# A change to a kernel

A Trainium2 kernel in Tile for eight cores. Each change is traced through the code before it is run; then its result is given, and at the end why.

## The inputs

From the reference program:

~~~python
D_MODEL = 1024
BATCH = 1
SEQ = 512
DEPTH = 2
N_A_LAYERS = DEPTH // 2
N_B_LAYERS = DEPTH - N_A_LAYERS
D_SSM = D_MODEL
SSM_GROUP = 16
N_GROUPS = D_SSM // SSM_GROUP
STATE = 64
N_HEADS = 16
HEAD_DIM = 64
D_ATT = N_HEADS * HEAD_DIM
D_FF = 2816
CONV_W = 3
Q_BLOCK = 128
EPS = 1e-6
DT_MIN = 1e-3
DT_MAX = 1e-1
kernel_name = "yoco_s5_stickbreaking_convffn"
_drawn_inputs = setup_float32
def setup_float32(seed: int = 0) -> dict:
    key = jax.random.key(0)
    ks = jax.random.split(key, 24)
    f32 = jnp.float32
    nrm = lambda k, shape, s: jax.random.normal(k, shape, f32) * s
    n_idx = jnp.arange(STATE, dtype=f32)
    return {
        "x": jax.random.normal(ks[0], (BATCH, SEQ, D_MODEL), f32),
        "norm_mix": 1.0 + nrm(ks[1], (DEPTH, D_MODEL), 0.02),
        "norm_ffn": 1.0 + nrm(ks[2], (DEPTH, D_MODEL), 0.02),
        "norm_kv": 1.0 + nrm(ks[3], (D_MODEL,), 0.02),
        "norm_final": 1.0 + nrm(ks[4], (D_MODEL,), 0.02),
        "ssm_w_in": nrm(ks[5], (N_A_LAYERS, D_MODEL, D_SSM), D_MODEL ** -0.5),
        "ssm_a_re": -0.5 * jnp.exp(nrm(ks[6], (N_A_LAYERS, N_GROUPS, STATE), 0.05)),
        "ssm_a_im": math.pi * n_idx + nrm(ks[7], (N_A_LAYERS, N_GROUPS, STATE), 0.01),
        "ssm_log_dt": jax.random.uniform(ks[8], (N_A_LAYERS, N_GROUPS), f32,
                                         minval=math.log(DT_MIN), maxval=math.log(DT_MAX)),
        "ssm_b_re": nrm(ks[9], (N_A_LAYERS, N_GROUPS, STATE, SSM_GROUP), (2 * SSM_GROUP) ** -0.5),
        "ssm_b_im": nrm(ks[10], (N_A_LAYERS, N_GROUPS, STATE, SSM_GROUP), (2 * SSM_GROUP) ** -0.5),
        "ssm_c_re": nrm(ks[11], (N_A_LAYERS, N_GROUPS, SSM_GROUP, STATE), (2 * STATE) ** -0.5),
        "ssm_c_im": nrm(ks[12], (N_A_LAYERS, N_GROUPS, SSM_GROUP, STATE), (2 * STATE) ** -0.5),
        "ssm_d": nrm(ks[13], (N_A_LAYERS, N_GROUPS, SSM_GROUP), 1.0),
        "ssm_w_glu": nrm(ks[14], (N_A_LAYERS, D_SSM, 2 * D_MODEL), D_SSM ** -0.5),
        "kv_w": nrm(ks[15], (D_MODEL, 2 * D_ATT), D_MODEL ** -0.5),
        "attn_w_q": nrm(ks[16], (N_B_LAYERS, D_MODEL, D_ATT), D_MODEL ** -0.5),
        "attn_w_o": nrm(ks[17], (N_B_LAYERS, D_ATT, D_MODEL), D_ATT ** -0.5),
        "ffn_w_up": nrm(ks[18], (DEPTH, D_MODEL, 2 * D_FF), D_MODEL ** -0.5),
        "ffn_conv_w": nrm(ks[19], (DEPTH, CONV_W, 1, D_FF), CONV_W ** -0.5),
        "ffn_conv_b": nrm(ks[20], (DEPTH, D_FF), 0.01),
        "ffn_w_down": nrm(ks[21], (DEPTH, D_FF, D_MODEL), D_FF ** -0.5),
    }
def setup_float32(seed=0):
    import zlib
    import numpy as np
    out = dict(_drawn_inputs(seed))
    spreads = {}
    factors = {'norm_mix': 5.397,
     'norm_ffn': 2.792,
     'norm_kv': 5.365,
     'norm_final': 2.871,
     'ssm_a_re': 8.0,
     'ssm_b_re': 3.203,
     'ssm_b_im': 3.168,
     'ssm_c_re': 3.215,
     'ssm_c_im': 3.161,
     'ffn_conv_b': 8.0}
    for name, (base, spread) in spreads.items():
        noise = np.random.default_rng([zlib.crc32(name.encode()), seed]).standard_normal(out[name].shape)
        drawn = base * np.exp(spread * noise) if base else spread * noise
        out[name] = __import__('jax').numpy.asarray(drawn.astype(out[name].dtype))
    for name, factor in factors.items():
        out[name] = (out[name] * factor).astype(out[name].dtype)
    return out
def setup_inputs():
    return {k: jnp.asarray(v).astype(jnp.bfloat16) for k, v in setup_float32(0).items()}
~~~

## The kernel

This version passes the check below. Parts that the changes do not touch are left out, as marked.

~~~python
import math
from contextlib import ExitStack
import numpy as np
import concourse.bass as bass
from concourse import mybir
G8 = [list(range(8))]
ACT = mybir.ActivationFunctionType
ALU = mybir.AluOpType
BF = mybir.dt.bfloat16
F32 = mybir.dt.float32
HF = mybir.dt.float16
AX8 = ("core_a", "core_b", "hbm")
TWO_PI = 6.2831845
MAGIC = 12582912.0
def input_shard_spec():
    return {
        "ssm_w_in": (None, None, AX8),
        "ssm_a_re": (None, AX8, None),
        "ssm_a_im": (None, AX8, None),
        "ssm_log_dt": (None, AX8),
        "ssm_b_re": (None, AX8, None, None),
        "ssm_b_im": (None, AX8, None, None),
# ... lines 23 to 30 left out
def _consts():
    p = np.arange(128)
    ident = np.eye(128)
    bmask = (p[:, None] // 16 == p[None, :] // 16).astype(np.float32)
# ... lines 35 to 44 left out
    kv = np.tile(np.arange(9)[None, :], (128, 1))
    cv = np.tile((8 * np.arange(64))[None, :], (128, 1))
# ... lines 47 to 52 left out
def kernel(tc, ins, outs):
# ... lines 54 to 58 left out
    NF = f32_np.shape[1]
    pid = nc.sync.partition_id()
    with tc.sbuf_pool(name="sb", bufs=1) as sb:
        def T(shape, dt, name, tag=None, bufs=1):
            if tag is None:
                return sb.tile(shape, dt, name=name)
            return sb.tile(shape, dt, name=name, tag=tag, bufs=bufs)
        ET = mybir.EngineType
        cur = [None, None]
        stack = ExitStack()
        def scratch(name, engines=()):
            stack.close()
            if name:
                cur[0] = stack.enter_context(tc.sbuf_pool(name=name, bufs=1, reuse_waits="tile"))
                cur[1] = stack.enter_context(tc.psum_pool(name="p" + name, bufs=1, reuse_waits="tile"))
                stack.enter_context(tc.manual_schedule(engines=set(engines)))
        scratch("sc1", (ET.Pool, ET.SP, ET.PE, ET.DVE, ET.Activation))
        def S(shape, dt, name, tag=None, bufs=1):
            if tag is None:
                return cur[0].tile(shape, dt, name=name)
            return cur[0].tile(shape, dt, name=name, tag=tag, bufs=bufs)
        def PS(tag, shape=(128, 512), dt=F32, bufs=None):
            return cur[1].tile(list(shape), dt, name=tag, tag=tag, bufs=bufs or {"mm": 6, "acc": 2, "tr": 2, "b4": 1}[tag])
        V, A, P, TE, SY = nc.vector, nc.scalar, nc.gpsimd, nc.tensor, nc.sync
        cf = T([128, NF], F32, "cf")
# ... lines 84 to 86 left out
        rowsA, rowsN, rowsB = T([16, 128], BF, "rowsA"), T([16, 128], BF, "rowsN"), T([24, 128], BF, "rowsB")
        bst = T([128, 2, 8, 16], BF, "bst")
        cnat = T([128, 192], BF, "cnat")
        win = T([128, 8, 128], BF, "win")
        dcol = T([128, 1], BF, "dcol")
        crow = T([8, 352], BF, "crow")
        wglu = T([128, 8, 2048], BF, "wglu")
        xr = [T([128, 256], BF, f"xr{h}") for h in range(2)]
# ... lines 95 to 99 left out
        gfin = T([128, 256], BF, "gfin")
        warm = T([128, 1], F32, "warm")
        V.memset(warm[:], 0.0)
        CA = [S([128, 9, 4, 48], HF, f"CA{i}") for i in range(2)]
        mm_ = [S([128, 8, 64], HF, f"m{i}") for i in range(2)]
        rho = S([128, 8, 32], F32, "rho")
        V.memset(rho[:, :, 0:1], 0.0)
        for i in range(2):
            V.memset(CA[i][:, :, :, 16:32], 0.0)
            V.memset(mm_[i][:, :, 0:1], 0.0)
        A.dma_start(out=rowsA[0:8, :], in_=ins["ssm_a_re"][0].unsqueeze(1).to_broadcast([8, 2, 64]))
        A.dma_start(out=rowsA[8:16, :], in_=ins["ssm_a_im"][0].unsqueeze(1).to_broadcast([8, 2, 64]))
        A.activation(warm[:], warm[:], ACT.Exp)
        P.dma_start(out=cb[:, 0:384], in_=b16_d[:, 0:384])
        P.dma_start(out=ldt[:], in_=ins["ssm_log_dt"][:, :].to_broadcast([128, 8]))
        for h in range(2):
            SY.dma_start(out=x0[32 * h:32 * h + 32, :], in_=ins["x"][0, bass.ds(pid * 32 + 256 * h, 32), :])
        P.dma_start(out=cf[:, 0:79], in_=f32_d[:, 0:79])
        P.dma_start(out=rowsN[:], in_=ins["norm_mix"].rearrange("l (k c) -> (l k) c", c=128))
        bre = ins["ssm_b_re"][0].rearrange("g p h -> p g h")
        bim = ins["ssm_b_im"][0].rearrange("g p h -> p g h")
        P.dma_start(out=cnat[:, 0:64], in_=ins["ssm_c_re"][0].rearrange("g h p -> (g h) p"))
        P.dma_start(out=cnat[:, 64:128], in_=ins["ssm_c_im"][0].rearrange("g h p -> (g h) p"))
        SY.dma_start(out=bst[0:64, 0], in_=bre)
        SY.dma_start(out=bst[64:128, 0], in_=bim)
        SY.dma_start(out=bst[0:64, 1], in_=bim)
        SY.dma_start(out=bst[64:128, 1], in_=bre)
        wsrc = ins["ssm_w_in"][0].rearrange("(k p) c -> p k c", p=128)
        for k in range(0, 8, 4):
            SY.dma_start(out=win[:, k:k + 4, :], in_=wsrc[:, k:k + 4, :])
        SY.dma_start(out=dcol[:], in_=ins["ssm_d"][0].rearrange("g h -> (g h)").unsqueeze(1))
        def load_glu(k, c, n):
            return SY.dma_start(out=wglu[:, k, c:c + n], in_=ins["ssm_w_glu"][0, 128 * k:128 * k + 128, c:c + n])
        for k in range(2):
            load_glu(k, 0, 1024)
        def load_rest(gate):
            d = SY.dma_start(out=rowsB[0:16, :], in_=ins["norm_ffn"].rearrange("l (k c) -> (l k) c", c=128))
            tc.add_manual_dep(d.ins, gate, mybir.DependencyInfo(mybir.DependencyClass.Sync, mybir.DependencyReason.DATA), reason="after the first gather")
            SY.dma_start(out=rowsB[16:24, :], in_=ins["norm_kv"].rearrange("(k c) -> k c", c=128))
            SY.dma_start(out=crow[0:6, :], in_=ins["ffn_conv_w"].rearrange("l t o c -> (l t o) c"))
            SY.dma_start(out=crow[6:8, :], in_=ins["ffn_conv_b"][:, :])
            for k in range(2, 8):
                load_glu(k, 0, 512)
                load_glu(k, 512, 512)
            for k in range(8):
                load_glu(k, 1024, 512)
                load_glu(k, 1536, 512)
                if k == 3:
                    SY.dma_start(out=cf[:, 79:207], in_=f32_d[:, 79:207])
                    for h in range(2):
                        for j in range(4):
                            SY.dma_start(out=xr[h][32 * j:32 * j + 32, :],
                                         in_=ins["x"][0, bass.ds(pid * 32 + 256 * h, 32), 256 * j:256 * j + 256])
            def load_ffn(l):
                src = ins["ffn_w_up"][l].rearrange("(k p) c -> p k c", p=128)
                for k in range(8):
                    SY.dma_start(out=wup[l][:, k, 0, :], in_=src[:, k, bass.ds(pid * 352, 352)])
                    SY.dma_start(out=wup[l][:, k, 1, :], in_=src[:, k, bass.ds(pid * 352 + 2816, 352)])
                for i in range(3):
                    n = 128 if i < 2 else 96
                    for c in range(0, 1024, 512):
                        SY.dma_start(out=wdn[l][0:n, i, c:c + 512], in_=ins["ffn_w_down"][l, 128 * i:128 * i + n, c:c + 512])
            load_ffn(0)
            kvs = ins["kv_w"].rearrange("(k p) c -> p k c", p=128)
            qsrc = ins["attn_w_q"][0].rearrange("(k p) c -> p k c", p=128)
            for k in range(0, 8, 2):
                SY.dma_start(out=wq[:, k:k + 2, :], in_=qsrc[:, k:k + 2, :])
                SY.dma_start(out=wkv[:, k:k + 2, 0, :], in_=kvs[:, k:k + 2, bass.ds(pid * 128, 128)])
                SY.dma_start(out=wkv[:, k:k + 2, 1, :], in_=kvs[:, k:k + 2, bass.ds(pid * 128 + 1024, 128)])
            SY.dma_start(out=cb[:, 384:896], in_=b16_d[:, 384:896])
            for k in range(8):
                for c in range(0, 1024, 512):
                    SY.dma_start(out=wo[:, k, c:c + 512], in_=ins["attn_w_o"][0, 128 * k:128 * k + 128, c:c + 512])
            load_ffn(1)
            for j in range(4):
                SY.dma_start(out=gfin[32 * j:32 * j + 32, :],
                             in_=ins["norm_final"][256 * j:256 * j + 256].unsqueeze(0).to_broadcast([32, 256]))
        ident, bmask, perm, tri, mones, cmask, bneg = (cb[:, 128 * i:128 * i + 128] for i in range(7))
        kvec, cvec, sel32 = cf[:, 0:9], cf[:, 9:73], cf[:, 79:207]
        sgn, nsgn, mev, mod_, hpi, mhalf = (cf[:, 73 + i:74 + i] for i in range(6))
        def allgather(src, name, n, tag=None, dt=HF, stream=None):
            dst = S([128, 8, n], dt, name, tag, 3)
            with tc.collective(replica_groups=G8, shared_outs=[dst[:]], sems=1, stream=stream) as cc:
                inc = cc.remote_dma_broadcast_einops(dst[:], src, remote_sem=cc.sems[0], repeat="R p f -> S p R f")
                cc.wait_inc(cc.sems[0], inc, acquire=[dst[:]])
            return dst
        def alltoall(src, shape, pattern, name, sizes=None, tag=None, stream=None):
            dst = S(shape, HF, name, tag, 2)
            with tc.collective(replica_groups=G8, shared_outs=[dst[:]], sems=1, stream=stream) as cc:
                inc = cc.remote_dma_broadcast_einops(dst[:], src, remote_sem=cc.sems[0], rearrange=pattern, sizes=sizes)
                cc.wait_inc(cc.sems[0], inc, acquire=[dst[:]])
            return dst
        R, RN = T([128, 16], F32, "R"), T([128, 16], F32, "RN")
# ... lines 193 to 195 left out
        are, aim = R[:, 0:8], R[:, 8:16]
# ... lines 197 to 201 left out
        def late_rows():
# ... lines 203 to 210 left out
            V.tensor_copy(cwt[0:96, 2, :], pt[0:96, 16:24])
        def heat(n, tag="tr"):
            wt = PS(tag)
            for _ in range(n):
                TE.matmul(wt[:, 0:384], ident, cb[:, 0:384], start=True, stop=True)
# ... lines 216 to 221 left out
        dt_ = S([128, 8], F32, "dt_")
        A.activation(dt_[:], ldt[:], ACT.Exp)
        ar, th = S([128, 8], F32, "ar"), S([128, 8], F32, "th")
        V.scalar_tensor_tensor(th[:], aim, 1.0 / (2 * math.pi), dt_[:], op0=ALU.mult, op1=ALU.mult)
        V.tensor_tensor(ar[:], are, dt_[:], ALU.mult)
        shk, shc = [128, 9, 8], [128, 8, 64]
        angk, rdk, mag = (S(shk, F32, n) for n in ("angk", "rdk", "mag"))
        angc, rdc = S(shc, F32, "angc"), S(shc, F32, "rdc")
        kb = kvec.unsqueeze(2).to_broadcast(shk)
        V.tensor_tensor(mag[:], ar[:].unsqueeze(1).to_broadcast(shk), kb, ALU.mult)
        A.activation(mag[:], mag[:], ACT.Exp)
        V.tensor_tensor(angk[:], th[:].unsqueeze(1).to_broadcast(shk), kb, ALU.mult)
        V.tensor_scalar(rdk[:], angk[:], MAGIC, MAGIC, op0=ALU.add, op1=ALU.subtract)
        V.tensor_tensor(angk[:], angk[:], rdk[:], ALU.subtract)
        ss0, jk0 = S([64, 4], F32, "ss0"), S([64, 1024], F32, "jk0")
        A.activation(jk0[:, 0:512], x0[:, 0:512], ACT.Square, accum_out=ss0[:, 0:1])
        V.tensor_tensor_reduce(jk0[:, 512:1024], x0[:, 512:1024], x0[:, 512:1024], 1.0, 1024e-6, ALU.mult, ALU.add, ss0[:, 1:2])
        V.tensor_scalar(ss0[:, 2:3], ss0[:, 0:1], ss0[:, 1:2], 1.0 / 1024, op0=ALU.add, op1=ALU.mult)
        P.tensor_tensor(ss0[:, 3:4], ss0[:, 2:3], mhalf[0:64], ALU.pow)
        rs0 = ss0[:, 3:4]
        def cos_sin(ang, shape, name):
            cs = S([shape[0], 2] + shape[1:], F32, "cs" + name)
            ab = S(shape, F32, "ab" + name)
            A.activation(cs[:, 1], ang[:], ACT.Sin, scale=TWO_PI)
            A.activation(ab[:], ang[:], ACT.Abs)
            A.activation(cs[:, 0], ab[:], ACT.Sin, scale=-TWO_PI, bias=hpi)
            return cs
        csk = cos_sin(angk, shk, "k")
        V.tensor_tensor(angc[:], th[:].unsqueeze(2).to_broadcast(shc), cvec.unsqueeze(1).to_broadcast(shc), ALU.mult)
        h0 = T([64, 1024], HF, "h0")
        V.tensor_scalar(h0[:], x0[:], rs0, None, op0=ALU.mult)
        pt = PS("tr", (128, 1024), HF)
        for b in range(8):
            TE.transpose(pt[:, 64 * b:64 * b + 64], h0[:, 128 * b:128 * b + 128], ident[0:64, 0:64])
        prn = PS("acc")
        TE.matmul(prn[:, 0:16], rowsN[:, :], ident[0:16, 0:16], start=True, stop=True)
        V.tensor_copy(RN[:], prn[:, 0:16])
        V.tensor_copy(cnat[:, 128:192], cnat[:, 0:64])
        ptc = PS("tr")
        for v in range(2):
            TE.matmul(ptc[:, 128 * v:128 * v + 128], cnat[:, 64 * v:64 * v + 128], ident, start=True, stop=True, skip_group_check=True)
        h0T = [T([128, 8, 32], HF, f"h0T{h}") for h in range(2)]
        h0g = [S([128, 8, 256], HF, f"h0g{h}") for h in range(2)]
        for h in range(2):
            gate = V.tensor_tensor(h0T[h][:], pt[:, 0:512].rearrange("p (b h t) -> p h b t", b=8, h=2)[:, h],
                                   g_nm0.unsqueeze(2).to_broadcast([128, 8, 32]), ALU.mult)
        with tc.collective(replica_groups=G8, shared_outs=[h0g[0][:], h0g[1][:]], sems=2) as cc:
            incs = [cc.remote_dma_broadcast_einops(h0g[h][:], h0T[h][:].rearrange("p k t -> p (k t)"), remote_sem=cc.sems[h],
                                                   repeat="R p f -> S p R f") for h in range(2)]
            for h in range(2):
                cc.wait_inc(cc.sems[h], incs[h], acquire=[h0g[h][:]])
        load_rest(gate.ins.name)
        ARI, ARh, ARx = S([128, 2, 9, 8], F32, "ARI"), S([128, 2, 9, 8], HF, "ARh"), S([128, 2, 8, 8, 16], HF, "ARx")
        V.tensor_tensor(ARI[:], csk[:], mag[:].unsqueeze(1).to_broadcast([128, 2, 9, 8]), ALU.mult)
        V.tensor_copy(ARh[:], ARI[:])
        XYc = S([128, 2, 8, 16], HF, "XYc")
        A.activation(XYc[:, 0].rearrange("p g h -> p (g h)"), ptc[:, 0:128], ACT.Copy, scale=sgn)
        A.mul(XYc[:, 1].rearrange("p g h -> p (g h)"), ptc[:, 128:256], -1.0)
        for v in range(2):
            A.copy(ARx[:, v], ARI[:, v, 0:8, :].unsqueeze(3).to_broadcast([128, 8, 8, 16]))
        V.tensor_scalar(am[:, 0], ARI[:, 0, 1, :], 1.0, None, op0=ALU.subtract)
        V.tensor_copy(am[:, 1], ARI[:, 1, 1, :])
        V.tensor_tensor(p1[:], am[:], are.unsqueeze(1).to_broadcast([128, 2, 8]), ALU.mult)
        V.tensor_tensor(p2[:], am[:], aim.unsqueeze(1).to_broadcast([128, 2, 8]), ALU.mult)
        V.tensor_tensor(f_[:, 0], p1[:, 0], p2[:, 1], ALU.add)
        V.tensor_tensor(f_[:, 1], p1[:, 1], p2[:, 0], ALU.subtract)
        V.tensor_tensor(f_[:], f_[:], den[:].unsqueeze(1).to_broadcast([128, 2, 8]), ALU.mult)
        V.tensor_scalar(bst[:, 1], bst[:, 1], nsgn, None, op0=ALU.mult)
        m1, m2 = (S([128, 2, 8, 16], F32, f"bm{i}") for i in range(2))
        XY = S([128, 2, 8, 16], HF, "XY")
        for mt, v in ((m1, 0), (m2, 1)):
            V.tensor_tensor(mt[:], bst[:], f_[:, v, :].unsqueeze(1).unsqueeze(3).to_broadcast([128, 2, 8, 16]), ALU.mult)
        V.tensor_tensor(XY[:, 0], m1[:, 0], m2[:, 1], ALU.add)
        V.tensor_tensor(XY[:, 1], m1[:, 1], m2[:, 0], ALU.subtract)
        def ks(a, k):
            return a.unsqueeze(1).to_broadcast([128, k, 8, 16])
        def kg(v, k):
            return ARh[:, v, 0:k, :].unsqueeze(3).to_broadcast([128, k, 8, 16])
        c1, c2 = S([128, 9, 8, 16], HF, "c1"), S([128, 9, 8, 16], HF, "c2")
        P.tensor_tensor(c1[:], ks(XYc[:, 0], 9), kg(0, 9), ALU.mult)
        P.tensor_tensor(c2[:], ks(XYc[:, 1], 9), kg(1, 9), ALU.mult)
        P.tensor_copy(rho[:, :, 1:32], mag[:, 8, :].unsqueeze(2).to_broadcast([128, 8, 31]))
        V.tensor_scalar(rdc[:], angc[:], MAGIC, MAGIC, op0=ALU.add, op1=ALU.subtract)
        V.tensor_tensor(angc[:], angc[:], rdc[:], ALU.subtract)
        csc = cos_sin(angc, shc, "c")
        cosT, sinT = csc[:, 0], csc[:, 1]
        q1, q2, AB = (S([128, 8, 8, 16], HF, n) for n in ("q1", "q2", "AB"))
        V.tensor_tensor(q1[:], ks(XY[:, 0], 8), ARx[:, 0], ALU.mult)
        V.tensor_tensor(q2[:], ks(XY[:, 1], 8), ARx[:, 1], ALU.mult)
        V.tensor_tensor(AB[:], q1[:], q2[:], ALU.add)
        heat(9)
        us = S([128, 8, 64], HF, "us")
        use = [S([128, 8, 64], HF, f"use{e}") for e in range(2)]
        upp = [None, None]
        def umm(h):
            upp[h] = PS("acc")
            h0v = h0g[h][:].rearrange("p r (k t) -> p k r t", k=8)
            for k in range(8):
                TE.matmul(upp[h][:, 0:256].rearrange("p (r t) -> p r t", r=8), win[:, k, :], h0v[:, k], start=(k == 0), stop=(k == 7), skip_group_check=True)
        def uev(h):
            src = upp[h][:, 0:256].rearrange("p (c r) -> p r c", r=8)
            A.activation(use[0][:, :, 32 * h:32 * h + 32], src, ACT.Copy, scale=mev)
            V.tensor_scalar(use[1][:, :, 32 * h:32 * h + 32], src, mod_, None, op0=ALU.mult)
            A.copy(us[:, :, 32 * h:32 * h + 32], src)
        W = S([128, 8, 192], HF, "W")
        pB = PS("b4", (128, 4, 512))
        def bmm(h):
            for v in range(2):
                for e in range(2):
                    for r in range(8):
                        for gp in range(4):
                            o = pB[:, gp, 256 * h:256 * h + 128].rearrange("p (e v c) -> p e v c", e=2, v=2)[:, e, v, :]
                            TE.matmul(o, W[32 * gp:32 * gp + 32, 7 - r, 64 * v:64 * v + 128], use[e][32 * gp:32 * gp + 32, r, 32 * h:32 * h + 32],
                                      start=(r == 0), stop=(r == 7), skip_group_check=True)
        umm(0)
        ptw = [PS("tr", (128, 4, 128), HF) for _ in range(2)]
        for k in range(8):
            TE.transpose(ptw[k // 4][:, k % 4, :], AB[:, k].rearrange("p g h -> p (g h)"), ident)
        A.copy(W[:, 0:4, 0:128], ptw[0][:])
        V.tensor_copy(W[:, 4:8, 0:128], ptw[1][:])
        uev(0)
        V.tensor_scalar(W[:, :, 128:192], W[:, :, 0:64], -1.0, None, op0=ALU.mult)
        gl = T([128, 1], F32, "gl")
        A.activation(gl[:], warm[:], ACT.Gelu_apprx_tanh)
        bmm(0)
        for e in range(2):
            V.tensor_tensor(CA[0][:, :, :, 32 * e:32 * e + 16],
                            c1[:].rearrange("p k (a e) h -> p k a e h", e=2)[:, :, :, e, :],
                            c2[:].rearrange("p k (a e) h -> p k a e h", e=2)[:, :, :, e, :], ALU.add)
        umm(1)
        Kr, Kj = S([128, 8, 128], HF, "Kr"), S([128, 9, 128], HF, "Kj")
        for half in range(2):
            pk = PS("tr")
            for jj in range(4):
                j = half * 4 + jj
                for e in range(2):
                    TE.matmul(pk[:, jj * 128:jj * 128 + 128].rearrange("p (a e h) -> p a e h", e=2, h=16)[:, :, e, :],
                              XY[:, 0].rearrange("p g h -> p (g h)"),
                              CA[0][:, j, :, 32 * e:32 * e + 16], start=(jj == 0 and e == 0), stop=True, skip_group_check=True)
            A.copy(Kr[:, half * 4:half * 4 + 4, :], pk[:].rearrange("p (j c) -> p j c", j=4))
            if half == 0:
                P.tensor_tensor(Kj[:, 0:4, :], Kr[:, 0:4, :], bmask.unsqueeze(1).to_broadcast([128, 4, 128]), ALU.mult)
        Bt, Bu, St = ([S([128, 8, 32], F32, f"{n}{h}") for h in range(2)] for n in ("Bt", "Bu", "St"))
        cr = S([128, 8], F32, "cr")
        def rot(h):
            c = slice(32 * h, 32 * h + 32)
            pv = pB[:, :, 256 * h:256 * h + 128].rearrange("p g (e v c) -> p v g e c", e=2, v=2)
            for t, v, tb in ((Bt, 0, cosT), (Bu, 1, sinT)):
                V.tensor_tensor(t[h][:].rearrange("p (g e) c -> p g e c", e=2), pv[:, v], tb[:, :, c].rearrange("p (g e) c -> p g e c", e=2), ALU.mult)
            V.tensor_tensor(Bt[h][:], Bt[h][:], Bu[h][:], ALU.add)
        def scan(h):
            if h:
                V.tensor_tensor(cr[:], St[0][:, :, 31], mag[:, 8, :], ALU.mult)
                V.tensor_tensor(Bt[1][:, :, 0], Bt[1][:, :, 0], cr[:], ALU.add)
            V.tensor_tensor_scan(St[h][:].rearrange("p g c -> p (g c)"), rho[:].rearrange("p g c -> p (g c)"),
                                 Bt[h][:].rearrange("p g c -> p (g c)"), 0.0, ALU.mult, ALU.add)
            n = 32 if h == 0 else 31
            for i, tb in enumerate((cosT, sinT)):
                V.tensor_tensor(mm_[i][:, :, 32 * h + 1:32 * h + 1 + n], tb[:, :, 32 * h:32 * h + n], St[h][:, :, 0:n], ALU.mult)
        for kk in range(0, 9, 3):
            px = PS("tr", (128, 3, 4, 2, 16))
            for e in range(2):
                TE.matmul(px[:, :, :, e, :], perm, CA[0][:, kk:kk + 3, :, 32 * e:32 * e + 16], start=(e == 0), stop=True, skip_group_check=True)
            o = CA[1][:, kk:kk + 3, :, :]
            for e in range(2):
                A.copy(o[:, :, :, 32 * e:32 * e + 16], px[:, :, :, e, :])
        rot(0)
        dcf = S([128, 1], F32, "dcf")
        V.tensor_copy(dcf[:], dcol[:])
        V.tensor_scalar(Kj[:, 8, :], ident, dcf[:], None, op0=ALU.mult)
        V.tensor_tensor(Kj[:, 4:8, :], Kr[:, 4:8, :], bmask.unsqueeze(1).to_broadcast([128, 4, 128]), ALU.mult)
        scan(0)
        uev(1)
        bmm(1)
        rot(1)
        scan(1)
        yg, ysb = [T([128, 8, 32], HF, f"yg{h}") for h in range(2)], [T([128, 8, 4, 8], HF, f"ysb{h}") for h in range(2)]
        for h in range(2):
            yp = PS("acc")
            ypv = yp[:, 0:256].rearrange("p (r c) -> p r c", r=8)
            c = slice(32 * h, 32 * h + 32)
            TE.matmul(ypv[:], Kj[:, 8, :], us[:, :, c], start=True, stop=False, skip_group_check=True)
            for j in range(8):
                TE.matmul(ypv[:, j:8, :], Kj[:, j, :], us[:, 0:8 - j, c], start=False, stop=False, skip_group_check=True)
            for i in range(2):
                for r in range(8):
                    for e in range(2):
                        for gp in range(4):
                            TE.matmul(ypv[32 * gp:32 * gp + 32, r, :], CA[i][:, r + 1, gp, 16 * e:16 * e + 32],
                                      mm_[i][:, 2 * gp + e, c], start=False, stop=(i == 1 and e == 1), skip_group_check=True)
            A.activation(ysb[h][:], yp[:, 0:256].rearrange("p (r s c) -> p s c r", r=8, s=8), ACT.Gelu_apprx_tanh)
            with tc.collective(replica_groups=G8, shared_outs=[yg[h][:]], sems=1, stream=h) as cc:
                inc = cc.remote_dma_broadcast_einops(yg[h][:], ysb[h][:].rearrange("p s c r -> p s (c r)"), remote_sem=cc.sems[0], rearrange="R p S f -> S p R f")
                cc.wait_inc(cc.sems[0], inc, acquire=[yg[h][:]])
        scratch("sc2", (ET.Pool, ET.SP, ET.PE, ET.DVE, ET.Activation))
        xs = [None, None]
        wqs, wks, wvs = (T([128, 8, 128], HF, n) for n in ("wqs", "wks", "wvs"))
        def fold():
            P.tensor_tensor(wqs[:], wq[:], g_nm1.unsqueeze(2).to_broadcast([128, 8, 128]), ALU.mult)
            P.tensor_tensor(wks[:], wkv[:, :, 0, :], g_kv.unsqueeze(2).to_broadcast([128, 8, 128]), ALU.mult)
            P.tensor_tensor(wvs[:], wkv[:, :, 1, :], g_kv.unsqueeze(2).to_broadcast([128, 8, 128]), ALU.mult)
        def rowpack(lhs, w, base, pz, c0):
            for k in range(8):
                for j in range(4):
                    TE.matmul(pz[32 * j:32 * j + 32, c0:c0 + 256], lhs(k), w[:, k, base + 256 * j:base + 256 * j + 256],
                              start=(k == 0), stop=(k == 7), skip_group_check=True)
        gz, sqs, hbs, hv, rss = {}, {}, {}, {}, {}
        def glu(h):
            gz[h] = PS("mm")
            for v in range(2):
                rowpack(lambda k: yg[h][:, k, :], wglu, 1024 * v, gz[h], 256 * v)
        def glu2(h):
            z = gz[h]
            sg = T([128, 256], F32, f"sg{h}")
            A.activation(sg[:], z[:, 256:512], ACT.Tanh, scale=0.5)
            V.scalar_tensor_tensor(sg[:], sg[:], 1.0, z[:, 0:256], op0=ALU.add, op1=ALU.mult)
            x1 = T([128, 256], F32, f"x1{h}")
            V.scalar_tensor_tensor(x1[:], sg[:], 0.5, xr[h][:], op0=ALU.mult, op1=ALU.add)
            xs[h] = x1
        def nsq(h, name):
            junk = S([128, 256], HF, "junk" + name, "junk", 2)
            ss = T([128, 1], F32, "ss" + name)
            A.activation(junk[:], xs[h][:], ACT.Square, accum_out=ss[:])
            sqs[h] = ss
        def nsel(h, name):
            pt = PS("tr")
            TE.matmul(pt[:, 0:1], sel32, sqs[h][:], start=True, stop=True)
            nt = T([128, 2], F32, "nt" + name)
            V.tensor_scalar(nt[:, 0:1], pt[:, 0:1], 1.0 / 1024, 1e-6, op0=ALU.mult, op1=ALU.add)
            P.tensor_tensor(nt[:, 1:2], nt[:, 0:1], mhalf, ALU.pow)
            rss[h] = nt[:, 1:2]
        def nhb(h, name):
            hb = T([128, 256], HF, "hb" + name)
            V.tensor_scalar(hb[:], xs[h][:], rss[h], None, op0=ALU.mult)
            hbs[h] = hb
# ... lines 457 to 472 left out
        def upmm(l, h, i, v):
            n = 128 if i < 2 else 96
            gus[l, h, i, v] = PS("mm")
            for k in range(8):
                TE.matmul(gus[l, h, i, v][0:n, 0:256].rearrange("p (r t) -> p r t", r=8),
                          wup[l][:, k, v, 128 * i:128 * i + n], hv[h][:, :, k, :],
                          start=(k == 0), stop=(k == 7), skip_group_check=True)
# ... lines 480 to 499 left out
        def upm(l, h, i):
            n = 128 if i < 2 else 96
            at = S([128, 256], HF, f"at{l}{h}{i}", "at", 6)
            V.tensor_tensor(at[0:n].rearrange("p (a s t) -> p s a t", a=2, s=8),
                            acs[l, h, i][0:n].rearrange("p (s a t) -> p s a t", s=8, a=2),
                            gus[l, h, i, 1][0:n, 0:256].rearrange("p (s a t) -> p s a t", s=8, a=2), ALU.mult)
            acts[l, h, i] = at
        def up(l, h, i):
            upg(l, h, i)
            upmm(l, h, i, 1)
            upc(l, h, i)
            upm(l, h, i)
# ... lines 512 to 526 left out
        def send(l, h):
            rvs[l, h] = alltoall(parts[l, h][:].rearrange("p j a c -> p (j a c)"), [128, 8, 256], "R (S t) (q c) -> S (q t) R c",
                                 f"rv{l}{h}", sizes={"q": 8, "t": 16}, tag="rv", stream=h)
# ... lines 530 to 543 left out
        def proj(h, w, pz, c0):
            for k in range(8):
                TE.matmul(pz[:, c0:c0 + 256].rearrange("p (r t) -> p r t", r=8), w[:, k, :], hv[h][:, :, k, :],
                          start=(k == 0), stop=(k == 7), skip_group_check=True)
        def qproj(h):
            qp = PS("mm")
            proj(h, wqs, qp, 0)
            qTs[h] = T([128, 256], HF, f"qT{h}")
            A.mul(qTs[h][:], qp[:, 0:256], 0.125)
        def kproj(h):
            kp = PS("mm")
            proj(h, wks, kp, 0)
            V.tensor_copy(kT[:, 256 * h:256 * h + 256], kp[:, 0:256])
        def vproj(h):
            vp = PS("mm")
            proj(h, wvs, vp, 0)
            vTs[h] = T([128, 256], HF, f"vT{h}")
            A.copy(vTs[h][:], vp[:, 0:256])
        def vtr(h):
            pt = PS("tr", (128, 1024), HF)
            for a in range(2):
                TE.transpose(pt[:, 128 * a:128 * a + 128], vTs[h][:, 128 * a:128 * a + 128], ident)
            V.tensor_copy(vv[:, 2 * h:2 * h + 2, :], pt[:, 0:256].rearrange("p (a c) -> p a c", a=2))
        def diag2(ap):
            return ap.rearrange("p (b c) -> p b c", c=128)[:, 0::2, :]
        def score(h, n, q):
# ... lines 570 to 579 left out
            L = S([128, 512], HF, "L" + nm, "L", 6)
            A.activation(L[:, 0:wd], z[:, 0:wd], ACT.Softplus)
            Ls[h, n, q] = L
        def maskL(h, n):
            L = Ls[h, n, h]
            if True:
                V.scalar_tensor_tensor(diag2(L[:, 0:384]), diag2(L[:, 0:384]), 60000.0, cmask.unsqueeze(1).to_broadcast([128, 2, 128]), op0=ALU.min, op1=ALU.mult)
        def weigh(h, n, q):
            z, L = zs[h, n, q], Ls[h, n, q]
            dg = q == h
            wd = 384 if dg else 512
            def acc(o, w, r):
                TE.matmul(o, w, r, start=False, stop=True, skip_group_check=True)
            if dg:
# ... lines 594 to 615 left out
        def osend(h):
            ob = T([128, 8, 32], HF, f"ob{h}")
            V.tensor_copy(ob[:], ops[h, 0][:, 0:256].rearrange("p (s t) -> p s t", s=8))
            obs[h] = alltoall(ob[:], [128, 8, 32], "R p S f -> S p R f", f"og{h}", stream=h)
        def oproj(h):
            wp = PS("mm")
            rowpack(lambda k: obs[h][:, k, :], wo, 0, wp, 0)
            x3 = T([128, 256], F32, f"x3{h}")
            V.tensor_tensor(x3[:], wp[:, 0:256], xs[h][:], ALU.add)
            xs[h] = x3
        def finish(h):
            fo = T([128, 256], BF, f"fo{h}")
            V.scalar_tensor_tensor(fo[:], xs[h][:], rss[h], gfin[:], op0=ALU.mult, op1=ALU.mult)
            fg = allgather(fo[:], f"fg{h}", 256, "gx", BF, stream=h)
            for j in range(4):
                (A if h and j % 2 else SY).dma_start(
                    out=out[0, 256 * h:256 * h + 256, 256 * j:256 * j + 256].rearrange("(r t) c -> t r c", r=8),
                    in_=fg[32 * j:32 * j + 32, :, :])
# ... lines 634 to 741 left out
        with tc.collective(replica_groups=G8, shared_outs=[dst[:]], sems=2, stream=1) as cc:
# ... lines 743 to 746 left out
            for c in range(2):
                cc.wait_inc(cc.sems[c], inc, acquire=[dst[64 * c:64 * c + 64]])
        heat(8)
        summ(1, 1, 0, 64)
# ... lines 751 to 756 left out
~~~

## The check

Each version is built for the chip and then run in the instruction-level simulator with its race detector on. The run must end, and the outputs must be finite and agree with the reference within bounds. A version can fail by a data race, a semaphore race, a deadlock, NaN or inf, wrong values, a read of memory that it has not written, or a refusal by the build. The simulator fills memory that was never written with NaN and refuses most reads of bytes that still belong to an earlier tile. Tile gives a tile its slot at its first write; tiles of one tag take their slots in the order in which the code first writes them, while other ready work may be reordered; a deadlock over slots is found when the kernel is built.

## Change 1, to the kernel above

~~~diff
--- before.py
+++ after.py
@@ -102,7 +102,7 @@
         V.memset(warm[:], 0.0)
         CA = [S([128, 9, 4, 48], HF, f"CA{i}") for i in range(2)]
         mm_ = [S([128, 8, 64], HF, f"m{i}") for i in range(2)]
-        rho = S([128, 8, 32], F32, "rho")
+        rho = S([128, 8, 64], F32, "rho")
         V.memset(rho[:, :, 0:1], 0.0)
         for i in range(2):
             V.memset(CA[i][:, :, :, 16:32], 0.0)
@@ -120,36 +120,32 @@
         bim = ins["ssm_b_im"][0].rearrange("g p h -> p g h")
         P.dma_start(out=cnat[:, 0:64], in_=ins["ssm_c_re"][0].rearrange("g h p -> (g h) p"))
         P.dma_start(out=cnat[:, 64:128], in_=ins["ssm_c_im"][0].rearrange("g h p -> (g h) p"))
-        SY.dma_start(out=bst[0:64, 0], in_=bre)
-        SY.dma_start(out=bst[64:128, 0], in_=bim)
-        SY.dma_start(out=bst[0:64, 1], in_=bim)
-        SY.dma_start(out=bst[64:128, 1], in_=bre)
+        bld = [(bst[0:64, 0], bre), (bst[64:128, 0], bim), (bst[0:64, 1], bim), (bst[64:128, 1], bre)]
         wsrc = ins["ssm_w_in"][0].rearrange("(k p) c -> p k c", p=128)
         for k in range(0, 8, 4):
             SY.dma_start(out=win[:, k:k + 4, :], in_=wsrc[:, k:k + 4, :])
-        SY.dma_start(out=dcol[:], in_=ins["ssm_d"][0].rearrange("g h -> (g h)").unsqueeze(1))
         def load_glu(k, c, n):
             return SY.dma_start(out=wglu[:, k, c:c + n], in_=ins["ssm_w_glu"][0, 128 * k:128 * k + 128, c:c + n])
-        for k in range(2):
-            load_glu(k, 0, 1024)
+        for i in range(5):
+            load_glu(i // 2, 1024 * (i % 2), 1024)
+            if i < 4:
+                SY.dma_start(out=bld[i][0], in_=bld[i][1])
         def load_rest(gate):
             d = SY.dma_start(out=rowsB[0:16, :], in_=ins["norm_ffn"].rearrange("l (k c) -> (l k) c", c=128))
             tc.add_manual_dep(d.ins, gate, mybir.DependencyInfo(mybir.DependencyClass.Sync, mybir.DependencyReason.DATA), reason="after the first gather")
             SY.dma_start(out=rowsB[16:24, :], in_=ins["norm_kv"].rearrange("(k c) -> k c", c=128))
             SY.dma_start(out=crow[0:6, :], in_=ins["ffn_conv_w"].rearrange("l t o c -> (l t o) c"))
             SY.dma_start(out=crow[6:8, :], in_=ins["ffn_conv_b"][:, :])
-            for k in range(2, 8):
-                load_glu(k, 0, 512)
-                load_glu(k, 512, 512)
-            for k in range(8):
-                load_glu(k, 1024, 512)
-                load_glu(k, 1536, 512)
-                if k == 3:
-                    SY.dma_start(out=cf[:, 79:207], in_=f32_d[:, 79:207])
-                    for h in range(2):
-                        for j in range(4):
-                            SY.dma_start(out=xr[h][32 * j:32 * j + 32, :],
-                                         in_=ins["x"][0, bass.ds(pid * 32 + 256 * h, 32), 256 * j:256 * j + 256])
+            SY.dma_start(out=dcol[:], in_=ins["ssm_d"][0].rearrange("g h -> (g h)").unsqueeze(1))
+            load_glu(2, 1024, 1024)
+            for k in range(3, 8):
+                load_glu(k, 0, 1024)
+                load_glu(k, 1024, 1024)
+            SY.dma_start(out=cf[:, 79:207], in_=f32_d[:, 79:207])
+            for h in range(2):
+                for j in range(4):
+                    SY.dma_start(out=xr[h][32 * j:32 * j + 32, :],
+                                 in_=ins["x"][0, bass.ds(pid * 32 + 256 * h, 32), 256 * j:256 * j + 256])
             def load_ffn(l):
                 src = ins["ffn_w_up"][l].rearrange("(k p) c -> p k c", p=128)
                 for k in range(8):
@@ -228,17 +224,20 @@
         angk, rdk, mag = (S(shk, F32, n) for n in ("angk", "rdk", "mag"))
         angc, rdc = S(shc, F32, "angc"), S(shc, F32, "rdc")
         kb = kvec.unsqueeze(2).to_broadcast(shk)
-        V.tensor_tensor(mag[:], ar[:].unsqueeze(1).to_broadcast(shk), kb, ALU.mult)
-        A.activation(mag[:], mag[:], ACT.Exp)
-        V.tensor_tensor(angk[:], th[:].unsqueeze(1).to_broadcast(shk), kb, ALU.mult)
-        V.tensor_scalar(rdk[:], angk[:], MAGIC, MAGIC, op0=ALU.add, op1=ALU.subtract)
-        V.tensor_tensor(angk[:], angk[:], rdk[:], ALU.subtract)
         ss0, jk0 = S([64, 4], F32, "ss0"), S([64, 1024], F32, "jk0")
         A.activation(jk0[:, 0:512], x0[:, 0:512], ACT.Square, accum_out=ss0[:, 0:1])
         V.tensor_tensor_reduce(jk0[:, 512:1024], x0[:, 512:1024], x0[:, 512:1024], 1.0, 1024e-6, ALU.mult, ALU.add, ss0[:, 1:2])
         V.tensor_scalar(ss0[:, 2:3], ss0[:, 0:1], ss0[:, 1:2], 1.0 / 1024, op0=ALU.add, op1=ALU.mult)
         P.tensor_tensor(ss0[:, 3:4], ss0[:, 2:3], mhalf[0:64], ALU.pow)
         rs0 = ss0[:, 3:4]
+        V.tensor_tensor(mag[:], ar[:].unsqueeze(1).to_broadcast(shk), kb, ALU.mult)
+        A.activation(mag[:], mag[:], ACT.Exp)
+        V.tensor_tensor(angk[:], th[:].unsqueeze(1).to_broadcast(shk), kb, ALU.mult)
+        V.tensor_scalar(rdk[:], angk[:], MAGIC, MAGIC, op0=ALU.add, op1=ALU.subtract)
+        V.tensor_tensor(angk[:], angk[:], rdk[:], ALU.subtract)
+        prn = PS("acc")
+        TE.matmul(prn[:, 0:16], rowsN[:, :], ident[0:16, 0:16], start=True, stop=True)
+        V.tensor_copy(cnat[:, 128:192], cnat[:, 0:64])
         def cos_sin(ang, shape, name):
             cs = S([shape[0], 2] + shape[1:], F32, "cs" + name)
             ab = S(shape, F32, "ab" + name)
@@ -247,16 +246,13 @@
             A.activation(cs[:, 0], ab[:], ACT.Sin, scale=-TWO_PI, bias=hpi)
             return cs
         csk = cos_sin(angk, shk, "k")
-        V.tensor_tensor(angc[:], th[:].unsqueeze(2).to_broadcast(shc), cvec.unsqueeze(1).to_broadcast(shc), ALU.mult)
         h0 = T([64, 1024], HF, "h0")
         V.tensor_scalar(h0[:], x0[:], rs0, None, op0=ALU.mult)
         pt = PS("tr", (128, 1024), HF)
         for b in range(8):
             TE.transpose(pt[:, 64 * b:64 * b + 64], h0[:, 128 * b:128 * b + 128], ident[0:64, 0:64])
-        prn = PS("acc")
-        TE.matmul(prn[:, 0:16], rowsN[:, :], ident[0:16, 0:16], start=True, stop=True)
         V.tensor_copy(RN[:], prn[:, 0:16])
-        V.tensor_copy(cnat[:, 128:192], cnat[:, 0:64])
+        V.tensor_tensor(angc[:], th[:].unsqueeze(2).to_broadcast(shc), cvec.unsqueeze(1).to_broadcast(shc), ALU.mult)
         ptc = PS("tr")
         for v in range(2):
             TE.matmul(ptc[:, 128 * v:128 * v + 128], cnat[:, 64 * v:64 * v + 128], ident, start=True, stop=True, skip_group_check=True)
@@ -275,10 +271,12 @@
         V.tensor_tensor(ARI[:], csk[:], mag[:].unsqueeze(1).to_broadcast([128, 2, 9, 8]), ALU.mult)
         V.tensor_copy(ARh[:], ARI[:])
         XYc = S([128, 2, 8, 16], HF, "XYc")
+        A.copy(ARx[:, 0], ARI[:, 0, 0:8, :].unsqueeze(3).to_broadcast([128, 8, 8, 16]))
         A.activation(XYc[:, 0].rearrange("p g h -> p (g h)"), ptc[:, 0:128], ACT.Copy, scale=sgn)
         A.mul(XYc[:, 1].rearrange("p g h -> p (g h)"), ptc[:, 128:256], -1.0)
-        for v in range(2):
-            A.copy(ARx[:, v], ARI[:, v, 0:8, :].unsqueeze(3).to_broadcast([128, 8, 8, 16]))
+        A.copy(ARx[:, 1], ARI[:, 1, 0:8, :].unsqueeze(3).to_broadcast([128, 8, 8, 16]))
+        P.tensor_scalar(rdc[:], angc[:], MAGIC, MAGIC, op0=ALU.add, op1=ALU.subtract)
+        P.tensor_tensor(angc[:], angc[:], rdc[:], ALU.subtract)
         V.tensor_scalar(am[:, 0], ARI[:, 0, 1, :], 1.0, None, op0=ALU.subtract)
         V.tensor_copy(am[:, 1], ARI[:, 1, 1, :])
         V.tensor_tensor(p1[:], am[:], are.unsqueeze(1).to_broadcast([128, 2, 8]), ALU.mult)
@@ -300,84 +298,60 @@
         c1, c2 = S([128, 9, 8, 16], HF, "c1"), S([128, 9, 8, 16], HF, "c2")
         P.tensor_tensor(c1[:], ks(XYc[:, 0], 9), kg(0, 9), ALU.mult)
         P.tensor_tensor(c2[:], ks(XYc[:, 1], 9), kg(1, 9), ALU.mult)
-        P.tensor_copy(rho[:, :, 1:32], mag[:, 8, :].unsqueeze(2).to_broadcast([128, 8, 31]))
-        V.tensor_scalar(rdc[:], angc[:], MAGIC, MAGIC, op0=ALU.add, op1=ALU.subtract)
-        V.tensor_tensor(angc[:], angc[:], rdc[:], ALU.subtract)
+        P.tensor_copy(rho[:, :, 1:64], mag[:, 8, :].unsqueeze(2).to_broadcast([128, 8, 63]))
         csc = cos_sin(angc, shc, "c")
         cosT, sinT = csc[:, 0], csc[:, 1]
         q1, q2, AB = (S([128, 8, 8, 16], HF, n) for n in ("q1", "q2", "AB"))
         V.tensor_tensor(q1[:], ks(XY[:, 0], 8), ARx[:, 0], ALU.mult)
         V.tensor_tensor(q2[:], ks(XY[:, 1], 8), ARx[:, 1], ALU.mult)
         V.tensor_tensor(AB[:], q1[:], q2[:], ALU.add)
-        heat(9)
-        us = S([128, 8, 64], HF, "us")
-        use = [S([128, 8, 64], HF, f"use{e}") for e in range(2)]
+        heat(6)
+        us, use = S([128, 8, 64], HF, "us"), S([128, 8, 2, 64], HF, "use")
         upp = [None, None]
         def umm(h):
             upp[h] = PS("acc")
             h0v = h0g[h][:].rearrange("p r (k t) -> p k r t", k=8)
             for k in range(8):
                 TE.matmul(upp[h][:, 0:256].rearrange("p (r t) -> p r t", r=8), win[:, k, :], h0v[:, k], start=(k == 0), stop=(k == 7), skip_group_check=True)
-        def uev(h):
-            src = upp[h][:, 0:256].rearrange("p (c r) -> p r c", r=8)
-            A.activation(use[0][:, :, 32 * h:32 * h + 32], src, ACT.Copy, scale=mev)
-            V.tensor_scalar(use[1][:, :, 32 * h:32 * h + 32], src, mod_, None, op0=ALU.mult)
-            A.copy(us[:, :, 32 * h:32 * h + 32], src)
+        def uview(h):
+            return upp[h][:, 0:256].rearrange("p (c r) -> p r c", r=8)
         W = S([128, 8, 192], HF, "W")
-        pB = PS("b4", (128, 4, 512))
-        def bmm(h):
-            for v in range(2):
-                for e in range(2):
-                    for r in range(8):
-                        for gp in range(4):
-                            o = pB[:, gp, 256 * h:256 * h + 128].rearrange("p (e v c) -> p e v c", e=2, v=2)[:, e, v, :]
-                            TE.matmul(o, W[32 * gp:32 * gp + 32, 7 - r, 64 * v:64 * v + 128], use[e][32 * gp:32 * gp + 32, r, 32 * h:32 * h + 32],
-                                      start=(r == 0), stop=(r == 7), skip_group_check=True)
         umm(0)
+        umm(1)
+        A.activation(use[:, :, 0, 0:32], uview(0), ACT.Copy, scale=mev)
+        V.tensor_scalar(use[:, :, 1, 0:32], uview(0), mod_, None, op0=ALU.mult)
         ptw = [PS("tr", (128, 4, 128), HF) for _ in range(2)]
         for k in range(8):
             TE.transpose(ptw[k // 4][:, k % 4, :], AB[:, k].rearrange("p g h -> p (g h)"), ident)
+        A.activation(use[:, :, 0, 32:64], uview(1), ACT.Copy, scale=mev)
+        V.tensor_scalar(use[:, :, 1, 32:64], uview(1), mod_, None, op0=ALU.mult)
         A.copy(W[:, 0:4, 0:128], ptw[0][:])
         V.tensor_copy(W[:, 4:8, 0:128], ptw[1][:])
-        uev(0)
         V.tensor_scalar(W[:, :, 128:192], W[:, :, 0:64], -1.0, None, op0=ALU.mult)
-        gl = T([128, 1], F32, "gl")
-        A.activation(gl[:], warm[:], ACT.Gelu_apprx_tanh)
-        bmm(0)
+        pB = PS("b4", (128, 4, 512))
+        for v in range(2):
+            for r in range(8):
+                for gp in range(4):
+                    o = pB[:, gp, 0:256].rearrange("p (v e c) -> p v e c", v=2, e=2)[:, v]
+                    TE.matmul(o, W[32 * gp:32 * gp + 32, 7 - r, 64 * v:64 * v + 128], use[32 * gp:32 * gp + 32, r],
+                              start=(r == 0), stop=(r == 7), skip_group_check=True)
+        for h in range(2):
+            A.copy(us[:, :, 32 * h:32 * h + 32], uview(h))
         for e in range(2):
             V.tensor_tensor(CA[0][:, :, :, 32 * e:32 * e + 16],
                             c1[:].rearrange("p k (a e) h -> p k a e h", e=2)[:, :, :, e, :],
                             c2[:].rearrange("p k (a e) h -> p k a e h", e=2)[:, :, :, e, :], ALU.add)
-        umm(1)
         Kr, Kj = S([128, 8, 128], HF, "Kr"), S([128, 9, 128], HF, "Kj")
+        dcf = S([128, 1], F32, "dcf")
+        V.tensor_copy(dcf[:], dcol[:])
+        V.tensor_scalar(Kj[:, 8, :], ident, dcf[:], None, op0=ALU.mult)
         for half in range(2):
-            pk = PS("tr")
-            for jj in range(4):
-                j = half * 4 + jj
-                for e in range(2):
-                    TE.matmul(pk[:, jj * 128:jj * 128 + 128].rearrange("p (a e h) -> p a e h", e=2, h=16)[:, :, e, :],
-                              XY[:, 0].rearrange("p g h -> p (g h)"),
-                              CA[0][:, j, :, 32 * e:32 * e + 16], start=(jj == 0 and e == 0), stop=True, skip_group_check=True)
-            A.copy(Kr[:, half * 4:half * 4 + 4, :], pk[:].rearrange("p (j c) -> p j c", j=4))
-            if half == 0:
-                P.tensor_tensor(Kj[:, 0:4, :], Kr[:, 0:4, :], bmask.unsqueeze(1).to_broadcast([128, 4, 128]), ALU.mult)
-        Bt, Bu, St = ([S([128, 8, 32], F32, f"{n}{h}") for h in range(2)] for n in ("Bt", "Bu", "St"))
-        cr = S([128, 8], F32, "cr")
-        def rot(h):
-            c = slice(32 * h, 32 * h + 32)
-            pv = pB[:, :, 256 * h:256 * h + 128].rearrange("p g (e v c) -> p v g e c", e=2, v=2)
-            for t, v, tb in ((Bt, 0, cosT), (Bu, 1, sinT)):
-                V.tensor_tensor(t[h][:].rearrange("p (g e) c -> p g e c", e=2), pv[:, v], tb[:, :, c].rearrange("p (g e) c -> p g e c", e=2), ALU.mult)
-            V.tensor_tensor(Bt[h][:], Bt[h][:], Bu[h][:], ALU.add)
-        def scan(h):
-            if h:
-                V.tensor_tensor(cr[:], St[0][:, :, 31], mag[:, 8, :], ALU.mult)
-                V.tensor_tensor(Bt[1][:, :, 0], Bt[1][:, :, 0], cr[:], ALU.add)
-            V.tensor_tensor_scan(St[h][:].rearrange("p g c -> p (g c)"), rho[:].rearrange("p g c -> p (g c)"),
-                                 Bt[h][:].rearrange("p g c -> p (g c)"), 0.0, ALU.mult, ALU.add)
-            n = 32 if h == 0 else 31
-            for i, tb in enumerate((cosT, sinT)):
-                V.tensor_tensor(mm_[i][:, :, 32 * h + 1:32 * h + 1 + n], tb[:, :, 32 * h:32 * h + n], St[h][:, :, 0:n], ALU.mult)
+            pk = PS("tr", (128, 4, 4, 2, 16))
+            for e in range(2):
+                TE.matmul(pk[:, :, :, e, :], XY[:, 0].rearrange("p g h -> p (g h)"), CA[0][:, 4 * half:4 * half + 4, :, 32 * e:32 * e + 16],
+                          start=(e == 0), stop=True, skip_group_check=True)
+            A.copy(Kr[:, half * 4:half * 4 + 4, :], pk[:].rearrange("p j a e h -> p j (a e h)"))
+            P.tensor_tensor(Kj[:, 4 * half:4 * half + 4, :], Kr[:, 4 * half:4 * half + 4, :], bmask.unsqueeze(1).to_broadcast([128, 4, 128]), ALU.mult)
         for kk in range(0, 9, 3):
             px = PS("tr", (128, 3, 4, 2, 16))
             for e in range(2):
@@ -385,34 +359,36 @@
             o = CA[1][:, kk:kk + 3, :, :]
             for e in range(2):
                 A.copy(o[:, :, :, 32 * e:32 * e + 16], px[:, :, :, e, :])
-        rot(0)
-        dcf = S([128, 1], F32, "dcf")
-        V.tensor_copy(dcf[:], dcol[:])
-        V.tensor_scalar(Kj[:, 8, :], ident, dcf[:], None, op0=ALU.mult)
-        V.tensor_tensor(Kj[:, 4:8, :], Kr[:, 4:8, :], bmask.unsqueeze(1).to_broadcast([128, 4, 128]), ALU.mult)
-        scan(0)
-        uev(1)
-        bmm(1)
-        rot(1)
-        scan(1)
-        yg, ysb = [T([128, 8, 32], HF, f"yg{h}") for h in range(2)], [T([128, 8, 4, 8], HF, f"ysb{h}") for h in range(2)]
+        gl = T([128, 1], F32, "gl")
+        A.activation(gl[:], warm[:], ACT.Gelu_apprx_tanh)
+        Bt, Bu, St = (S([128, 8, 64], F32, n) for n in ("Bt", "Bu", "St"))
+        pv = pB[:, :, 0:256].rearrange("p g (v e c) -> p v g e c", e=2, v=2)
+        for t, v, tb in ((Bt, 0, cosT), (Bu, 1, sinT)):
+            V.tensor_tensor(t[:].rearrange("p (g e) c -> p g e c", e=2), pv[:, v], tb.rearrange("p (g e) c -> p g e c", e=2), ALU.mult)
+        V.tensor_tensor(Bt[:], Bt[:], Bu[:], ALU.add)
+        V.tensor_tensor_scan(St[:].rearrange("p g c -> p (g c)"), rho[:].rearrange("p g c -> p (g c)"),
+                             Bt[:].rearrange("p g c -> p (g c)"), 0.0, ALU.mult, ALU.add)
+        for i, tb in enumerate((cosT, sinT)):
+            V.tensor_tensor(mm_[i][:, :, 1:64], tb[:, :, 0:63], St[:, :, 0:63], ALU.mult)
+        heat(2)
+        yp = PS("acc")
+        ypv = yp[:].rearrange("p (r c) -> p r c", r=8)
+        TE.matmul(ypv[:], Kj[:, 8, :], us[:], start=True, stop=False, skip_group_check=True)
+        for j in range(8):
+            TE.matmul(ypv[:, j:8, :], Kj[:, j, :], us[:, 0:8 - j, :], start=False, stop=False, skip_group_check=True)
+        for i in range(2):
+            for r in range(8):
+                for e in range(2):
+                    for gp in range(4):
+                        TE.matmul(ypv[32 * gp:32 * gp + 32, r, :], CA[i][:, r + 1, gp, 16 * e:16 * e + 32],
+                                  mm_[i][:, 2 * gp + e, :], start=False, stop=(i == 1 and e == 1), skip_group_check=True)
+        ysb = T([128, 8, 2, 4, 8], HF, "ysb")
         for h in range(2):
-            yp = PS("acc")
-            ypv = yp[:, 0:256].rearrange("p (r c) -> p r c", r=8)
-            c = slice(32 * h, 32 * h + 32)
-            TE.matmul(ypv[:], Kj[:, 8, :], us[:, :, c], start=True, stop=False, skip_group_check=True)
-            for j in range(8):
-                TE.matmul(ypv[:, j:8, :], Kj[:, j, :], us[:, 0:8 - j, c], start=False, stop=False, skip_group_check=True)
-            for i in range(2):
-                for r in range(8):
-                    for e in range(2):
-                        for gp in range(4):
-                            TE.matmul(ypv[32 * gp:32 * gp + 32, r, :], CA[i][:, r + 1, gp, 16 * e:16 * e + 32],
-                                      mm_[i][:, 2 * gp + e, c], start=False, stop=(i == 1 and e == 1), skip_group_check=True)
-            A.activation(ysb[h][:], yp[:, 0:256].rearrange("p (r s c) -> p s c r", r=8, s=8), ACT.Gelu_apprx_tanh)
-            with tc.collective(replica_groups=G8, shared_outs=[yg[h][:]], sems=1, stream=h) as cc:
-                inc = cc.remote_dma_broadcast_einops(yg[h][:], ysb[h][:].rearrange("p s c r -> p s (c r)"), remote_sem=cc.sems[0], rearrange="R p S f -> S p R f")
-                cc.wait_inc(cc.sems[0], inc, acquire=[yg[h][:]])
+            A.activation(ysb[:, :, h], yp[:].rearrange("p (r h s c) -> p h s c r", r=8, h=2, s=8)[:, h], ACT.Gelu_apprx_tanh)
+        yg = T([128, 8, 64], HF, "yg")
+        with tc.collective(replica_groups=G8, shared_outs=[yg[:]], sems=1, stream=1) as cc:
+            inc = cc.remote_dma_broadcast_einops(yg[:], ysb[:].rearrange("p s h c r -> p s (h c r)"), remote_sem=cc.sems[0], rearrange="R p S f -> S p R f")
+            cc.wait_inc(cc.sems[0], inc, acquire=[yg[:]])
         scratch("sc2", (ET.Pool, ET.SP, ET.PE, ET.DVE, ET.Activation))
         xs = [None, None]
         wqs, wks, wvs = (T([128, 8, 128], HF, n) for n in ("wqs", "wks", "wvs"))
@@ -428,8 +404,10 @@
         gz, sqs, hbs, hv, rss = {}, {}, {}, {}, {}
         def glu(h):
             gz[h] = PS("mm")
-            for v in range(2):
-                rowpack(lambda k: yg[h][:, k, :], wglu, 1024 * v, gz[h], 256 * v)
+            for k in range(8):
+                for j in range(4):
+                    TE.matmul(gz[h][32 * j:32 * j + 32, :].rearrange("p (v c) -> p v c", v=2), yg[:, k, 32 * h:32 * h + 32],
+                              wglu[:, k, :].rearrange("p (v c) -> p v c", v=2)[:, :, 256 * j:256 * j + 256], start=(k == 0), stop=(k == 7), skip_group_check=True)
         def glu2(h):
             z = gz[h]
             sg = T([128, 256], F32, f"sg{h}")
~~~

### Trace

1. Hunks in order.
   - `rho` goes from [128,8,32] to [128,8,64].
   - The `bst` loads are interleaved with five `load_glu` calls. `dcol` and the remaining `wglu` loads move into or within `load_rest`, and the `cf`/`xr` loads follow them.
   - The `ss0` chain moves ahead of `mag`/`angk`. `prn` (tag "acc") and the `cnat[:,128:192]` copy move earlier, and `angc` moves later.
   - `ARx` copies are reordered. The `rdc`/`angc` reduction moves from Vector to GpSimd.
   - `use` becomes one tile [128,8,2,64]. Both `umm` calls come first, the `pB` layout becomes (v e c) with c=64, and `us` is copied later.
   - `pk` is shaped (4,4,2,16), and all of `Kj[:,0:8]` comes from GpSimd.
   - Rotation, scan and `mm_` run over 64 chunks at once, and `cr` goes.
   - `yp` fills a bank; `ysb` and `yg` become single tiles with one collective on `stream=1`.
   - `glu` uses matmuls of 512 columns.

2. Is `wglu` still fully loaded? `load_glu(i // 2, 1024 * (i % 2), 1024)` gives (0,0), (0,1024), (1,0), (1,1024), (2,0). Then `load_glu(2, 1024, 1024)` and k=3..7 with both halves give 16 blocks, none missing. `bld` issues its four entries at i=0..3. `cf[:, 79:207]` and all eight `xr` pieces remain.

3. `dcol` is now loaded behind a DMA that waits on `gate`. Could Vector wait on itself? `V.tensor_copy(dcf[:], dcol[:])` stands after `gate` in Vector order, and `gate` needs only `pt` and `RN`. The queue in front holds `rowsB` and `crow`, untagged tiles. No cycle.

4. Early normalisation. Vector: `ss0[:,1:2]`, `ss0[:,2:3]` (after ScalarE's Square), `mag`, `angk`, `rdk`, the `cnat` copy, `h0`. ScalarE: Square, then Exp on `mag`. GpSimd: the pow. Each reads something produced without a later item of its own queue. `prn` is written on PE before the transposes and read by `V.tensor_copy(RN[:], prn[:, 0:16])` before `gate` reads `g_nm0`. `angc` is written before `P.tensor_scalar(rdc...)`.

5. Is the GpSimd reduction legal? Both operands are fp32 SBUF tiles, so the ban on PSUM is not touched. Both instructions work partition for partition, so the Q7 cores read only their own partitions, and Tile supplies the waits. The rounding trick needs the intermediate rounded to fp32; the Trainium skill says the ordinary elementwise path on GpSimd computes in fp32. It does not discuss this two-op form, a small residue of doubt.

6. Slots of "acc" (2): `prn` slot 0, `upp[0]` slot 1, `upp[1]` slot 0 once `RN` is copied, `yp` slot 1 once `uview(0)` has its three reads. The last is `A.copy(us...)`, which comes on ScalarE before the `Kr` and `CA[1]` copies and waits on nothing from `yp`. Slots of "tr" (2): `pt`, `ptc`, heat, `ptw` pair, `pk` pair, three `px`, heat. The first heat needs `pt` read by `gate`; the `ptw` pair needs `XYc` read from `ptc`, earlier on ScalarE; `pk` needs the `W` copies, which `bmm`'s replacement already required. With b4's four banks the total is 8. No cycle appears.

7. `use` indices: `uview(0)` is [128,8,32], written to `use[:, :, 0, 0:32]`; e=1 and h=1 fill the other three quarters, before the matmuls. Stationary `W[32gp:+32, 7-r, 64v:64v+128]` is 32×128; moving `use[32gp:+32, r]` is [32,2,64], 128 columns; `o` is [128,2,64] at columns 128v..128v+127 of bank gp. For v=0, r=0..7 finishes before v=1, r=0 sets start. The Trainium skill says such a start clears bits over the bank but not data, so v=0 keeps its sums. Row tiles gp=0..3 write distinct banks, so no row-tile collision.

8. `pk`: e=0 starts the bank and writes 256 strided columns; e=1 without start meets clear bits and overwrites its own 256. `CA[0][:, 0:4]`, then `[:, 4:8]`, match j=0..7, laid out (j a e h), equal to the old 128j + 32a + 16e + h. `Kj` halves 0:4 and 4:8 come from GpSimd, row 8 from Vector.

9. Does one scan replace two plus a carry? `rho[:,:,0]` is 0, entries 1..63 are `mag[:,8]`. Flattened, position 64g multiplies the state by 0, restarting each group; position 64g+32 multiplies by rho, which is what `cr` added. `mm_[i][:, :, 1:64]` takes St 0..62; column 0 keeps its memset. `pv[:, v]` is [128,4,2,64], matching the views of `Bt` and `tb`. One PSUM input each.

10. `yp`: column 64r + c, 512 fp32, exactly one bank. The first matmul starts all 512; j=7 writes `ypv[:,7:8]` from `us[:,0:1]`, 64 columns. The CA terms write 32 partitions × 64 columns without start. `ysb`: c splits as h·32 + s·4 + c', so `(r h s c)` matches. `us` is full before, both halves by `A.copy`.

11. Collective: `ysb` as [128,8,64], order (h c r); `yg[:, R, 32h + 8c + r]`. `glu` takes `yg[:, k, 32h:32h+32]`, the old `yg[h][:, k, :]`. Output [32,2,256] against `wglu` viewed [128,2,1024] sliced 256j: N=512, v blocks at 0 and 256 as `glu2` expects. Starts at k=0 clear only quadrant j. Does dropping stream 0 here unorder something? `cc.wait_inc(... acquire=[yg[:]])` still guards every read, and `yg` has its own untagged slot. Use of `yg` elsewhere in left-out lines cannot be seen.

12. Space: `rho` grows 1024 bytes; `Bt/Bu/St` stay 6144, `ysb`/`yg` 1024 each, `cr` goes. The whole total cannot be formed, but growth is small.

13. Weighing: every fused index, start flag and slot order closes. The riskiest new access is the joint `yg` with its single gather, closed by `acquire=[yg[:]]` and the slice `32 * h:32 * h + 32`. Residual doubts are the GpSimd rounding and the unseen lines. A pass is the forecast.

Verdict before the run: it passes the check (chance of passing: 86 in 100).

### Result

The version passed the check.

## Why change 1 passed

A near version read memory that it had not written, or went out of bounds:

~~~text
concourse.bass_interp.WorkerFailure: Worker process crashed during simulation: 1 (exit code 1), 2 (exit code 1), 3 (exit code 1), 4 (exit code 1), 5 (exit code 1), 6 (exit code 1), 7 (exit code 1), 8 (exit code 1)
Worker 1 raised RuntimeError: Attempt to read data for sbuf tensor Kj_499 (id: 80) accessed memory that's uninitialized
(The other workers' errors are in this exception's `raised`, and on stderr.)
~~~

From that version to this one:

~~~diff
--- before.py
+++ after.py
@@ -343,4 +343,7 @@
                             c2[:].rearrange("p k (a e) h -> p k a e h", e=2)[:, :, :, e, :], ALU.add)
         Kr, Kj = S([128, 8, 128], HF, "Kr"), S([128, 9, 128], HF, "Kj")
+        dcf = S([128, 1], F32, "dcf")
+        V.tensor_copy(dcf[:], dcol[:])
+        V.tensor_scalar(Kj[:, 8, :], ident, dcf[:], None, op0=ALU.mult)
         for half in range(2):
             pk = PS("tr", (128, 4, 4, 2, 16))
~~~

One place where this rewrite can break, as the near version shows, is row 8 of `Kj`. The change deletes the block after `rot(0)` that held `dcf`, `V.tensor_copy(dcf[:], dcol[:])` and `V.tensor_scalar(Kj[:, 8, :], ident, dcf[:], None, op0=ALU.mult)`. It puts those three lines back ahead of the `half` loop. That loop writes only `Kj[:, 4 * half:4 * half + 4, :]`, rows 0 to 7, so the Vector line is the only printed writer of row 8.

The first matmul into `ypv` reads `Kj[:, 8, :]`. The near version differs by exactly those three lines, and its run stopped with "sbuf tensor Kj_499 ... accessed memory that's uninitialized". The message names the tensor, not the reading instruction; that matmul is the likely one, since the other `Kj` reads use `j` from 0 to 7. The rule, that a read of never-written bytes such as this one is refused, comes from the check and the message.

The source holds as well. `dcol` now loads inside `load_rest`, behind a DMA held on `gate`. `gate` precedes the `dcf` copy on Vector and does not depend on it, so no cycle forms, and the wait that Tile supplies for the `dcol` load can be met before the copy reads it. The other fusions stay consistent: 64-chunk scan, zeroed `rho[:, :, 0:1]`, full-bank `yp` and one `yg`.

The trace in hindsight. Step 8 decided the point that the near run tests, with "`Kj` halves 0:4 and 4:8 come from GpSimd, row 8 from Vector", and step 3 traced `dcol` to `dcf`. Step 13 nevertheless ranked the joint `yg` gather as the riskiest access, not row 8. Recounted: 16 `wglu` blocks; 8 PSUM banks (2 + 2 + 4); 1024 bytes of growth in `rho`; 6144 bytes for `Bt`, `Bu`, `St` before and after. Step 6 rests partly on left-out lines, since earlier "acc" or "tr" tiles may be written there; step 4 relies on `g_nm0`, whose definition is left out. The pass shows that the slots do not deadlock and that, in the simulator, the two-op GpSimd rounding of step 5 keeps the outputs within the bounds; it does not show which slot each tile took, and the rounding on the chip is not run.

To carry over. When a fused rewrite deletes a block that filled one slice of a tile, check that every index the later matmuls read, here `Kj[:, 8, :]` beyond the loop's rows 0 to 7, still has a writer, and that the writer's own source is loaded without waiting on it.
